# A change to a kernel

A Trainium2 kernel in Tile. Each change is traced through the code before it is run; then its result is given, and at the end why.

## The inputs

From the reference program:

~~~python
D_MODEL = 1024
BATCH = 1
SEQ = 256
DEPTH = 1
DEC_BATCH = 1
DEC_SEQ = 1024
PAST_LEN = 128
MLA_HEADS = 16
QK_NOPE = 64
QK_ROPE = 32
V_DIM = 64
Q_LORA = 384
KV_LORA = 256
ROPE_THETA = 10000.0
DIL_CONFIGS = ((128, 1), (512, 4), (2048, 16))
DIL_HEADS_PER_GROUP = 4
DIL_HEADS = DIL_HEADS_PER_GROUP * len(DIL_CONFIGS)
DIL_HEAD_DIM = 64
D_FF = 2816
CONV_WIDTH = 3
Q_BLOCK = 128
EPS = 1e-6
IN_SPLITS = (Q_LORA, KV_LORA, QK_ROPE, 3 * DIL_HEADS * DIL_HEAD_DIM, D_MODEL, D_MODEL)
IN_COLS = Q_LORA + KV_LORA + QK_ROPE + 3 * DIL_HEADS * DIL_HEAD_DIM + 2 * D_MODEL
kernel_name = 'hybrid_mla_dilated_convffn_adaln_encoder'
_drawn_inputs = setup_inputs
def setup_inputs(seed: int = 0) -> dict:
    key = jax.random.key(seed)
    ks = jax.random.split(key, 24)
    f32 = jnp.float32
    def nrm(k, shape, fan_in):
        return jax.random.normal(k, shape, f32) * (fan_in ** -0.5)
    def gain(k, shape):
        return 1.0 + 0.05 * jax.random.normal(k, shape, f32)
    L = DEPTH
    return {
        'x_prompt': jax.random.normal(ks[0], (BATCH, SEQ, D_MODEL), f32),
        'x_sample': jax.random.normal(ks[1], (DEC_BATCH, DEC_SEQ, D_MODEL), f32),
        'c_prompt': jax.random.normal(ks[2], (BATCH, D_MODEL), f32),
        'c_sample': jax.random.normal(ks[3], (DEC_BATCH, D_MODEL), f32),
        'ada_w': nrm(ks[4], (L, D_MODEL, 6 * D_MODEL), D_MODEL),
        'ada_b': 0.02 * jax.random.normal(ks[5], (L, 6 * D_MODEL), f32),
        'norm1_g': gain(ks[6], (L, D_MODEL)),
        'w_in': nrm(ks[7], (L, D_MODEL, IN_COLS), D_MODEL),
        'q_norm_g': gain(ks[8], (L, Q_LORA)),
        'kv_norm_g': gain(ks[9], (L, KV_LORA)),
        'w_uq': nrm(ks[10], (L, Q_LORA, MLA_HEADS * (QK_NOPE + QK_ROPE)), Q_LORA),
        'w_ukv': nrm(ks[11], (L, KV_LORA, MLA_HEADS * (QK_NOPE + V_DIM)), KV_LORA),
        'p_a': nrm(ks[12], (L, MLA_HEADS * V_DIM, D_MODEL), MLA_HEADS * V_DIM),
        'p_b': nrm(ks[13], (L, DIL_HEADS_PER_GROUP * DIL_HEAD_DIM, D_MODEL), DIL_HEADS_PER_GROUP * DIL_HEAD_DIM),
        'w_out': nrm(ks[14], (L, D_MODEL, D_MODEL), D_MODEL),
        'norm2_g': gain(ks[15], (L, D_MODEL)),
        'w_up': nrm(ks[16], (L, D_MODEL, 2 * D_FF), D_MODEL),
        'conv_w': nrm(ks[17], (L, CONV_WIDTH, D_FF), CONV_WIDTH),
        'conv_b': 0.02 * jax.random.normal(ks[18], (L, D_FF), f32),
        'w_down': nrm(ks[19], (L, D_FF, D_MODEL), D_FF),
        'normf_g': gain(ks[20], (D_MODEL,)),
    }
def setup_inputs(seed=0):
    import zlib
    import numpy as np
    out = dict(_drawn_inputs(seed))
    spreads = {}
    factors = {'norm1_g': 2.966, 'q_norm_g': 8.0, 'kv_norm_g': 6.303, 'conv_b': 6.439, 'norm2_g': 3.683}
    for name, (base, spread) in spreads.items():
        noise = np.random.default_rng([zlib.crc32(name.encode()), seed]).standard_normal(out[name].shape)
        drawn = base * np.exp(spread * noise) if base else spread * noise
        out[name] = __import__('jax').numpy.asarray(drawn.astype(out[name].dtype))
    for name, factor in factors.items():
        out[name] = (out[name] * factor).astype(out[name].dtype)
    return out
~~~

## The kernel

This version passes the check below. Parts that the changes do not touch are left out, as marked.

~~~python
from contextlib import ExitStack
import concourse.bass as bass
import concourse.tile as tile
from concourse import mybir
from concourse.masks import make_identity
from concourse._compat import with_exitstack
F32 = mybir.dt.float32
F32R = mybir.dt.float32r
AF = mybir.ActivationFunctionType
ALU = mybir.AluOpType
AX = mybir.AxisListType
PSUM = bass.MemoryType.PSUM
P = 128
D = 1024
KD = D // P
SS = 1024
SP = 256
T = SS + SP
NT = T // P
NS = SS // P
CH = ((0, 512), (512, 512), (1024, 256))
REQ = (0, 0, 1)
EPS = 1e-6
QLR, KVL = 384, 256
NH = 16
DFF = 2816
NF = DFF // P
OFF_KV = QLR
OFF_KR = QLR + KVL
OFF_D = OFF_KR + 32
OFF_GA = OFF_D + 2304
OFF_GB = OFF_GA + D
STEP_S = (1, 4, 8)
STEP_P = (1, 2, 2)
MSCALE = 96 ** -0.5
# ... lines 36 to 45 left out
):
# ... lines 47 to 49 left out
    def mk(pool, shape, dt=F32, tag=None, bufs=None):
        count[0] += 1
        kw = {}
        if bufs is not None:
            kw["bufs"] = bufs
        return pool.tile(shape, dt, name=f"{tag or 't'}_{count[0]}", tag=tag or f"u{count[0]}", **kw)
    def open_pool(name, side=None, space=None):
        kw = dict(space=space) if space is not None else dict(side=side)
        cm = tc.tile_pool(name=name, bufs=1, reuse_waits="tile", **kw)
        return cm, cm.__enter__()
    def close_pool(cm):
        cm[0].__exit__(None, None, None)
    def f32(ap):
        return ap.bitcast(F32)
    def dve_tt(out, a, b, op):
        nc.vector.tensor_tensor(out=out, in0=a, in1=b, op=op)
    def pool_tt(out, a, b, op):
        nc.gpsimd.tensor_tensor(out=out, in0=a, in1=b, op=op)
    def sub_dve(out, a, h):
        dve_tt(out, a, f32(h), ALU.subtract)
    def sub_pool(out, a, h):
        pool_tt(out, a, f32(h), ALU.subtract)
    def mm3(ps, wh, wl, xh, xl):
        n = len(wh)
        for k in range(n):
            nc.tensor.matmul(ps, lhsT=wh[k], rhs=xh[k], start=(k == 0), stop=False)
            nc.tensor.matmul(ps, lhsT=wh[k], rhs=xl[k], start=False, stop=False)
        for k in range(n):
            nc.tensor.matmul(ps, lhsT=wl[k], rhs=xh[k], start=False, stop=(k == n - 1))
    const = ctx.enter_context(tc.tile_pool(name="const", bufs=1, side="left"))
    dram = ctx.enter_context(tc.tile_pool(name="dram", bufs=1, space=bass.MemoryType.DRAM))
# ... lines 81 to 90 left out
    gt_d = dram.tile([2, KD, 2, P], F32, name="gt_d")
    ga_d = dram.tile([KD, P, T], F32, name="ga_d")
    mb_d = dram.tile([KD, P, T], F32, name="mb_d")
    st_d = dram.tile([2, 3, 2, 2, T], F32, name="st_d")
    wt_d = dram.tile([2, 3, 2, T], F32, name="wt_d")
    kr_d = dram.tile([2, 33, T], F32R, name="kr_d")
    v_d = dram.tile([KD, P, NT, 2, 2, 64], F32R, name="v_d")
    m_d = dram.tile([NH, T], F32R, name="m_d")
    qr_d = dram.tile([2, 4 * P, T], F32R, name="qr_d")
    oa_d = dram.tile([KD, P, T], F32, name="oa_d")
    z_d = dram.tile([KD, 2, T], F32, name="z_d")
    rz_d = dram.tile([KD, 2, T], F32, name="rz_d")
    x2_d = dram.tile([NT, P, D], F32, name="x2_d")
    def x_rows(i):
        return xs[i * P:(i + 1) * P, :] if i < NS else xp[(i - NS) * P:(i - NS + 1) * P, :]
    def newton(y, v, t, tt, ts):
        tt(t, y, y, ALU.mult)
        tt(t, t, v, ALU.mult)
        ts(out=t, in0=t, scalar1=-0.5, scalar2=1.5, op0=ALU.mult, op1=ALU.add)
        tt(y, y, t, ALU.mult)
    def rstd_small(pool, ssq, n, scale, tag):
        v = mk(pool, [P, n], tag=tag + "v", bufs=2)
        s = mk(pool, [P, n], tag=tag + "s", bufs=2)
        y = mk(pool, [P, n], tag=tag + "y", bufs=2)
        nc.vector.tensor_scalar(out=v, in0=ssq, scalar1=scale, scalar2=EPS, op0=ALU.mult, op1=ALU.add)
        nc.scalar.activation(out=s, in_=v, func=AF.Sqrt)
        nc.vector.reciprocal(out=y, in_=s)
        newton(y, v, s, dve_tt, nc.vector.tensor_scalar)
        return y
    def ada_chunk(c, load, bank, tile_):
        ps = [bank() for _ in range(2)]
# ... lines 122 to 137 left out
    def gain_cols(dst, s_, v0, half):
        hs = slice(4 * half, 4 * half + 4)
        for r in range(2):
            nc.vector.scalar_tensor_tensor(out=dst[:, hs, r], in0=modT[:, KD * s_ + 4 * half:KD * s_ + 4 * half + 4, r], scalar=1.0,
                                           in1=vecT[:, v0 + 4 * half:v0 + 4 * half + 4], op0=ALU.add, op1=ALU.mult)
    def gate_rows(w, s_, bank, tile_):
        ps = bank()
        nc.tensor.transpose(ps[0:2 * KD, 0:P], modT[:, KD * s_:KD * s_ + KD, :].rearrange("p k r -> p (k r)"), ident)
        t = tile_()
        nc.vector.tensor_copy(t[0:2 * KD, 0:P], ps[0:2 * KD, 0:P])
        nc.sync.dma_start(out=gt_d[w].rearrange("k r p -> (k r) p"), in_=t[0:2 * KD, 0:P])
    def modulate(tpool, ps, n, scale, shift, dst_h, dst_l, tag="modt", bufs=3):
        t = mk(tpool, [P, 512], tag=tag, bufs=bufs)
        nc.scalar.activation(out=t[:, 0:n], in_=ps, func=AF.Identity, scale=scale, bias=shift)
        nc.vector.tensor_copy(dst_h, t[:, 0:n])
        sub_pool(dst_l, t[:, 0:n], dst_h)
    def load_w(pool, src, m, kn, bufs, tag="w"):
        kt = src.shape[0] // P
        wh, wl = [], []
        for k0 in range(0, kt, kn):
            n = min(kn, kt - k0)
            raw = mk(pool, [P, kn, m], tag=tag + "r", bufs=bufs[0])
            nc.sync.dma_start(out=raw[:, 0:n, :], in_=src[k0 * P:(k0 + n) * P, :].rearrange("(k p) m -> p k m", p=P))
            h = mk(pool, [P, kn, m], F32R, tag=tag + "h", bufs=bufs[1])
            lo = mk(pool, [P, kn, m], F32R, tag=tag + "l", bufs=bufs[2])
            nc.scalar.copy(out=h[:, 0:n, :], in_=raw[:, 0:n, :])
            sub_pool(lo[:, 0:n, :], raw[:, 0:n, :], h[:, 0:n, :])
            wh += [h[:, k, :] for k in range(n)]
            wl += [lo[:, k, :] for k in range(n)]
        return wh, wl
# ... lines 168 to 171 left out
    def bankA():
        return mk(psA[1], [P, 512], tag="tr", bufs=8)
# ... lines 174 to 195 left out
        c0, n = CH[c]
# ... lines 197 to 217 left out
    for c, (c0, n) in enumerate(CH):
# ... lines 219 to 235 left out
    WB = (2, 4, 4)
# ... lines 237 to 239 left out
    def rtile(dt=F32):
        return mk(cpl, [P, T], dt, tag="R", bufs=11)
    def stile():
        return mk(cpl, [P, 512], tag="sm", bufs=6)
    def pp():
        return mk(psC[1], [P, 512], tag="pp", bufs=2)
    def cls(ap, g, i):
        if i < NS:
            v, st, base = ap[:, 0:SS], STEP_S[g], i * P
        else:
            v, st, base = ap[:, SS:T], STEP_P[g], (i - NS) * P
        if st == 1:
            return v[:, base:base + P]
        v = v.rearrange("p (i r) -> p r i", r=st)
        r, o = divmod(base, v.shape[2])
        return v[:, r, o:o + P]
    def by_class(ap, g, c):
        c0, n = CH[c]
        st = STEP_S[g] if c < 2 else STEP_P[g]
        if st == 1:
            return ap[:, c0:c0 + n]
        if c < 2:
            return ap[:, 0:SS].rearrange("p (r i) -> p i r", r=st)[:, c0 // st:(c0 + n) // st, :]
        return ap[:, SS:T].rearrange("p (r i) -> p i r", r=st)
    def natural(ap, g, c):
        st = STEP_S[g] if c < 2 else STEP_P[g]
        return ap if st == 1 else ap.rearrange("p (i r) -> p i r", r=st)
    V0 = [(0, 64)] + [(64 + P * j, P) for j in range(7)] + [(960, 64), (1024, P), (1152, P)]
    vts = []
    for g in range(3):
        col = OFF_D + 1536 + 256 * g
        wh, wl = [], []
# ... lines 272 to 333 left out
    for _ in project(0, 0, qk[0, 0]):
        pass
    for pair in range(2):
        nts = []
        for g in range(3):
# ... lines 339 to 357 left out
            for i in range(NT):
# ... lines 359 to 399 left out
                for bi, (b, off, m) in enumerate(blocks):
                    for h in range(2):
                        hs = slice(64 * h, 64 * h + 64)
                        vc = P * pair + 64 * h
                        nc.tensor.matmul(oo[h][hs, :], lhsT=vg[b][0:m, vc:vc + 64],
                                         rhs=pt[0:m, 256 * bi + P * h:256 * bi + P * h + P],
                                         start=(bi == 0), stop=(bi == len(blocks) - 1), tile_position=(0, 64 * h))
                for h in range(2):
                    hs = slice(64 * h, 64 * h + 64)
                    if h:
                        nc.vector.tensor_copy(cls(nt, g, i)[hs, :], oo[h][hs, :])
                    else:
                        nc.scalar.copy(out=cls(nt, g, i)[hs, :], in_=oo[h][hs, :])
                next(side, None)
            nts.append(nt)
            ps = pp()
            nc.tensor.transpose(ps[0:40, 0:P], stat, ident)
# ... lines 417 to 419 left out
        RW = 36
# ... lines 421 to 423 left out
        for g in range(3):
            st, sp_ = STEP_S[g], STEP_P[g]
            for s, full in ((0, mx), (1, zs)):
                ld = stile()[0:RW, 0:P] if g else full[:, 0, :]
                for h in range(2):
                    src = st_d[pair, g, s, h]
                    for d0, nb, lo_, hi, r_ in ((NS * h, NS, 0, SS, st), (32 + 2 * h, 2, SS, T, sp_)):
                        if r_ == 1:
                            nc.sync.dma_start(out=ld[d0:d0 + nb, :], in_=src[lo_:hi].rearrange("(b n) -> b n", n=P))
# ... lines 433 to 435 left out
                if g:
                    for rows_, r_ in ((slice(0, 2 * NS), st), (slice(32, RW), sp_)):
                        nc.vector.tensor_copy(full[rows_, g].rearrange("b (i r) -> b i r", r=r_),
                                              ld[rows_].rearrange("b (r i) -> b i r", r=r_))
# ... lines 440 to 445 left out
        dve_tt(zs, mx, zs, ALU.mult)
        dve_tt(lo, zs[:, 0], zs[:, 1], ALU.add)
        dve_tt(lo, lo, zs[:, 2], ALU.add)
        nc.vector.reciprocal(out=lo, in_=lo)
        for g in range(3):
            dve_tt(mx[:, g], mx[:, g], lo, ALU.mult)
            for h in range(2):
                nc.sync.dma_start(out=wt_d[pair, g, h, 0:SS].rearrange("(b n) -> b n", n=P), in_=mx[NS * h:NS * h + NS, g])
                nc.sync.dma_start(out=wt_d[pair, g, h, SS:T].rearrange("(b n) -> b n", n=P), in_=mx[32 + 2 * h:34 + 2 * h, g])
        oh, ol = rtile(F32R), rtile(F32R)
        for c, (c0, n) in enumerate(CH):
            cs_ = slice(c0, c0 + n)
            for g in range(3):
                wb = stile()
                for h in range(2):
                    nc.sync.dma_start(out=wb[64 * h:64 * h + 64, 0:n], in_=wt_d[pair, g, h, cs_].partition_broadcast(64))
                pool_tt(nts[g][:, cs_], nts[g][:, cs_], wb[:, 0:n], ALU.mult)
            dve_tt(nts[0][:, cs_], nts[0][:, cs_], nts[1][:, cs_], ALU.add)
            dve_tt(nts[0][:, cs_], nts[0][:, cs_], nts[2][:, cs_], ALU.add)
            nc.scalar.copy(out=oh[:, cs_], in_=nts[0][:, cs_])
            sub_dve(ol[:, cs_], nts[0][:, cs_], oh[:, cs_])
        obH.append(oh)
        obL.append(ol)
    if "ob" in dbg:
        for p_ in range(2):
            nc.sync.dma_start(out=dbg["ob"][p_], in_=f32(obH[p_]))
            nc.sync.dma_start(out=dbg["ob"][2 + p_], in_=f32(obL[p_]))
    def gate(col, finish):
        wh, wl = load_w(wpl, w_in[:, col:col + P], P, 4, WB)
        for c, (c0, n) in enumerate(CH):
            ps = pp()
            mm3(ps[:, 0:n], wh, wl, [t[:, c0:c0 + n] for t in hH], [t[:, c0:c0 + n] for t in hL])
            s = stile()
            nc.scalar.activation(out=s[:, 0:n], in_=ps[:, 0:n], func=AF.Sigmoid)
            finish(c, c0, n, s)
    def spare():
        return mk(psC[1], [P, 512], tag="PT", bufs=2)
    for m in range(KD):
        def put(c, c0, n, s, m=m):
            nc.sync.dma_start(out=ga_d[m, :, c0:c0 + n], in_=s[:, 0:n])
# ... lines 486 to 491 left out
    for m in range(KD):
        bh, bl = load_w(wpl, p_b[:, P * m:P * m + P], P, 4, WB)
        def fin(c, c0, n, s, m=m, bh=bh, bl=bl):
            ps = spare()
            mm3(ps[:, 0:n], bh, bl, [t[:, c0:c0 + n] for t in obH], [t[:, c0:c0 + n] for t in obL])
            dve_tt(s[:, 0:n], ps[:, 0:n], s[:, 0:n], ALU.mult)
            nc.sync.dma_start(out=mb_d[m, :, c0:c0 + n], in_=s[:, 0:n])
        gate(OFF_GB + P * m, fin)
    close_pool(psC)
    close_pool(ccm)
    if "ga" in dbg:
        nc.sync.dma_start(out=dbg["ga"], in_=ga_d)
        nc.sync.dma_start(out=dbg["mb"], in_=mb_d)
    if stop == "C":
        close_pool(wcm)
        close_pool(hcm)
        return
    lcm = open_pool("lat", "right")
    cqH = [mk(lcm[1], [P, T], F32R) for _ in range(3)]
    cqL = [mk(lcm[1], [P, T], F32R) for _ in range(3)]
    ckH = [mk(lcm[1], [P, T], F32R) for _ in range(2)]
    ckL = [mk(lcm[1], [P, T], F32R) for _ in range(2)]
    bcm = open_pool("b", "right")
    bpl = bcm[1]
    psB = open_pool("psB", space=PSUM)
    def bt_():
        return mk(bpl, [P, 512], tag="sm", bufs=8)
    def pb():
        return mk(psB[1], [P, 512], tag="pb", bufs=4)
    def latent(col, kn, width, v0, dh, dl):
        sums = [None] * 3
        raws = [mk(bpl, [P, T], tag="raw", bufs=3) for _ in range(kn)]
        for j in range(kn):
            wh, wl = load_w(wpl, w_in[:, col + P * j:col + P * j + P], P, 4, WB)
            for c, (c0, n) in enumerate(CH):
                ps = pb()
                mm3(ps[:, 0:n], wh, wl, [t[:, c0:c0 + n] for t in hH], [t[:, c0:c0 + n] for t in hL])
                nc.vector.tensor_copy(raws[j][:, c0:c0 + n], ps[:, 0:n])
                if j == 0:
                    sums[c] = mk(bpl, [P, n], tag=f"sum{c}", bufs=1)
                    nc.scalar.activation(out=sums[c], in_=ps[:, 0:n], func=AF.Square)
                else:
                    q = bt_()
                    nc.scalar.activation(out=q[:, 0:n], in_=ps[:, 0:n], func=AF.Square)
                    pool_tt(sums[c], sums[c], q[:, 0:n], ALU.add)
        ps = pb()
        for i in range(NT):
# ... lines 539 to 541 left out
        for c, (c0, n) in enumerate(CH):
            rep = pb()
            for o in range(n // P):
                dg = mk(bpl, [P, P], tag="dg", bufs=4)
                nc.vector.tensor_scalar(out=dg, in0=ident, scalar1=y[:, 4 * c + o:4 * c + o + 1], scalar2=None, op0=ALU.mult)
                nc.tensor.matmul(rep[:, P * o:P * o + P], lhsT=ones, rhs=dg, start=True, stop=True)
            for j in range(kn):
                t = bt_()
                nc.vector.scalar_tensor_tensor(out=t[:, 0:n], in0=raws[j][:, c0:c0 + n], scalar=vecT[:, v0 + j:v0 + j + 1],
# ... lines 551 to 553 left out
    SWAP = [(i + 16) % 32 for i in range(32)]
    def rope(ps, rows_, c, put, co, si, sw, h, lo):
        c0, n = CH[c]
        nc.sync.dma_start(out=co[0:rows_, 0:n], in_=rope_cos[0:rows_, c0:c0 + n])
        nc.sync.dma_start(out=si[0:rows_, 0:n], in_=rope_sin[0:rows_, c0:c0 + n])
        r = slice(0, rows_)
        nc.vector.stream_shuffle(sw[r, 0:n], ps[r, 0:n], SWAP)
        dve_tt(co[r, 0:n], ps[r, 0:n], co[r, 0:n], ALU.mult)
        pool_tt(si[r, 0:n], sw[r, 0:n], si[r, 0:n], ALU.mult)
        dve_tt(co[r, 0:n], co[r, 0:n], si[r, 0:n], ALU.add)
        nc.scalar.copy(out=h[r, 0:n], in_=co[r, 0:n])
        (sub_pool if c == 1 else sub_dve)(lo[r, 0:n], co[r, 0:n], h[r, 0:n])
        put(h, lo)
    one = bt_()
    nc.vector.memset(one[0:10, 0:P], 1.0)
    nc.sync.dma_start(out=f32(kr_d)[0, 32].rearrange("(a b) -> a b", b=P), in_=one[0:10, 0:P])
    latent(OFF_KV, 2, KVL, V_KN, ckH, ckL)
    wh, wl = load_w(bpl, w_in[:, OFF_KR:OFF_KR + 32], 32, 8, (1, 1, 1), tag="wk")
    for c, (c0, n) in enumerate(CH):
        ps = pb()
        mm3(ps[0:32, 0:n], wh, wl, [t[:, c0:c0 + n] for t in hH], [t[:, c0:c0 + n] for t in hL])
        def put(h, lo, c0=c0, n=n):
            nc.sync.dma_start(out=f32(kr_d)[0, 0:32, c0:c0 + n], in_=f32(h)[0:32, 0:n])
            nc.sync.dma_start(out=f32(kr_d)[1, 0:32, c0:c0 + n], in_=f32(lo)[0:32, 0:n])
        rope(ps, 32, c, put, bt_(), bt_(), bt_(), *[mk(bpl, [P, 512], F32R, tag=t, bufs=2) for t in ("rh", "rl")])
    latent(0, 3, QLR, V_QN, cqH, cqL)
    close_pool(hcm)
    close_pool(psB)
    close_pool(bcm)
    mcm = open_pool("m", "left")
    mpl = mcm[1]
    psM = open_pool("psM", space=PSUM)
    okeep = {}
    def mi():
        return mk(psM[1], [P, 512], tag="mi", bufs=2)
    def ms(dt=F32, tag="ms", bufs=2):
        return mk(mpl, [P, 512], dt, tag=tag, bufs=bufs)
    qts = {}
    kts = {}
    vts = {}
    accs = {}
    def value_load(p_):
        vts[p_] = mk(mpl, [P, NT, 2, 2, 64], F32R, tag="V", bufs=2)
        nc.sync.dma_start(out=f32(vts[p_]), in_=f32(v_d)[p_])
    def project_pair(p_, what):
        src, xh, xl, dst, bufs = (w_uq, cqH, cqL, qts, 4) if what == "q" else (w_ukv, ckH, ckL, kts, 3)
        wh, wl = load_w(wpl, src[:, P * p_:P * p_ + P], P, 3, WB)
        ts_ = [[mk(mpl, [P, T], F32R, tag=what + s, bufs=bufs) for s in "HL"] for _ in range(2)]
        for c0, n in CH:
            ps = mi()
            mm3(ps[:, 0:n], wh, wl, [t[:, c0:c0 + n] for t in xh], [t[:, c0:c0 + n] for t in xl])
            nc.scalar.copy(out=ts_[0][0][:, c0:c0 + n], in_=ps[:, 0:n])
            sub_dve(ts_[0][1][:, c0:c0 + n], ps[:, 0:n], ts_[0][0][:, c0:c0 + n])
            yield
        for s in range(2):
            nc.sync.dma_start(out=f32(ts_[1][s])[0:64, :], in_=f32(ts_[0][s])[64:128, :])
        for hh in range(2):
            h = 2 * p_ + hh
            for s in range(2):
                if what == "q":
                    nc.sync.dma_start(out=f32(ts_[hh][s])[64:96, :], in_=f32(qr_d)[s, 32 * h:32 * h + 32, :])
                else:
                    e = 33 - s
                    nc.sync.dma_start(out=f32(ts_[hh][s])[64:64 + e, :], in_=f32(kr_d)[s, 0:e])
            dst[h] = ts_[hh]
    def row_max(h):
        qh, ql = qts[h]
        kh = kts[h][0]
        m2 = mk(mpl, [P, NS, 2], tag="m2", bufs=2)
        nm = mk(mpl, [P, NT], tag="nm", bufs=2)
        for i in range(NT):
            a = qh[0:96, P * i:P * i + P]
            if i < NS:
                for c in range(2):
                    ps = mi()
                    nc.tensor.matmul(ps, lhsT=a, rhs=kh[0:96, 512 * c:512 * c + 512], start=True, stop=True)
                    nc.vector.reduce_max(out=m2[:, i, c:c + 1], in_=ps, axis=AX.X)
                    yield
            else:
                ps = mi()
                nc.tensor.matmul(ps[:, 0:256], lhsT=a, rhs=kh[0:96, SS:T], start=True, stop=True)
                nc.vector.reduce_max(out=nm[:, i:i + 1], in_=ps[:, 0:256], axis=AX.X)
        yield
        dve_tt(nm[:, 0:NS], m2[:, :, 0], m2[:, :, 1], ALU.max)
        ps = mi()
        nc.tensor.transpose(ps[0:NT, 0:P], nm, ident)
        mr = mk(mpl, [NT, P], F32R, tag="mr", bufs=2)
        nc.scalar.activation(out=mr, in_=ps[0:NT, 0:P], func=AF.Copy, scale=-1.0)
        nc.sync.dma_start(out=f32(m_d)[h].rearrange("(i q) -> i q", q=P), in_=f32(mr))
        nc.sync.dma_start(out=f32(ql)[96:97, :], in_=f32(m_d)[h:h + 1, :])
        yield
    def soft(ps):
        p_, ph, pl = ms(tag="p", bufs=3), ms(F32R, "ph", 3), ms(F32R, "pl", 3)
        nc.scalar.activation(out=p_, in_=ps, func=AF.Exp, scale=MSCALE)
        nc.scalar.activation(out=ph, in_=ps, func=AF.Exp, scale=MSCALE)
        sub_dve(pl, p_, ph)
        return p_, ph, pl
    def finish_o(o, h, c0, n):
        hh = h % 2
        hs = slice(64 * hh, 64 * hh + 64)
        keep = h // 2 == KD - 1
        t = (okeep["o"][:, c0:c0 + n] if keep else ms()[:, 0:n])[hs]
        nc.scalar.copy(out=t, in_=o[0:64, 0:n])
        dve_tt(t, o[64:128, 0:n], t, ALU.add)
        if not keep:
            nc.sync.dma_start(out=oa_d[h // 2, hs, c0:c0 + n], in_=t)
    def row_sums(p2):
        for c0, n in CH:
            zb = mi()
            for g in range(2):
                nc.tensor.matmul(zb[32 * g:32 * g + 32, 0:n], lhsT=ones[:, 0:32], rhs=accs[2 * p2 + g][:, c0:c0 + n],
                                 start=True, stop=True, tile_position=(0, 32 * g))
            zr = ms()
            nc.scalar.copy(out=zr[0:64, 0:n], in_=zb[0:64, 0:n])
            for g in range(2):
                nc.sync.dma_start(out=z_d[p2, g:g + 1, c0:c0 + n], in_=zr[32 * g:32 * g + 1, 0:n])
            yield
        zc = mk(mpl, [P, 20], tag="zc", bufs=2)
        nc.sync.dma_start(out=zc, in_=z_d[p2].rearrange("g (a b) -> (g a) b", b=20))
        nc.vector.reciprocal(out=zc, in_=zc)
        nc.sync.dma_start(out=rz_d[p2].rearrange("g (a b) -> (g a) b", b=20), in_=zc)
    def attend(h, side, slots):
        qh, ql = qts[h]
        kh, kl = kts[h]
        v = vts[h // 2]
        hh = h % 2
        acc = accs[h] = mk(mpl, [P, T], tag="acc", bufs=3)
        o = [mk(psM[1], [P, 512], tag="O", bufs=2) for _ in range(2)]
        done = [0.0, 0]
        def fill():
            done[0] += slots / 15.0
            while done[1] < done[0]:
                done[1] += 1
                next(side, None)
        def scores(kt, ps, c0, n):
            ks = slice(P * kt, P * kt + P)
            cs_ = slice(c0, c0 + n)
            nc.tensor.matmul(ps, lhsT=kh[0:96, ks], rhs=qh[0:96, cs_], start=True, stop=False)
            nc.tensor.matmul(ps, lhsT=kl[0:96, ks], rhs=qh[0:96, cs_], start=False, stop=False)
            nc.tensor.matmul(ps, lhsT=kh[0:97, ks], rhs=ql[0:97, cs_], start=False, stop=True)
        def values(kt, pair_):
            for c in range(2):
                _, ph, pl = pair_[c]
                w = v[:, kt, hh].rearrange("p s d -> p (s d)")
                nc.tensor.matmul(o[c], lhsT=w, rhs=ph, start=(kt == 0), stop=False)
                nc.tensor.matmul(o[c], lhsT=w, rhs=pl, start=False, stop=(kt == NS - 1))
        pend = None
        for kt in range(NS):
            got = []
            for c in range(2):
                ps = mk(psM[1], [P, 512], tag="S", bufs=4)
                scores(kt, ps, 512 * c, 512)
                e = soft(ps)
                a = acc[:, 512 * c:512 * c + 512]
                if kt == 0:
                    nc.gpsimd.tensor_scalar(out=a, in0=e[0], scalar1=1.0, scalar2=1.0, op0=ALU.mult, op1=ALU.mult)
                else:
                    pool_tt(a, a, e[0], ALU.add)
                got.append(e)
                fill()
            if pend is not None:
                values(kt - 1, pend)
            pend = got
        ps = mk(psM[1], [P, 512], tag="S", bufs=4)
        for j in range(2):
            scores(NS + j, ps[:, 256 * j:256 * j + 256], SS, 256)
        e = soft(ps)
        pool_tt(acc[:, SS:T], e[0][:, 0:256], e[0][:, 256:512], ALU.add)
        values(NS - 1, pend)
        for c in range(2):
            finish_o(o[c], h, 512 * c, 512)
        op = mk(psM[1], [P, 512], tag="O", bufs=2)
        for j in range(2):
            for q in range(2):
                nc.tensor.matmul(op[:, 0:256], lhsT=v[:, NS + j, hh].rearrange("p s d -> p (s d)"),
                                 rhs=e[1 + q][:, 256 * j:256 * j + 256], start=(j == 0 and q == 0), stop=(j == 1 and q == 1))
        finish_o(op, h, SS, 256)
        for _ in side:
            pass
    def chain(*gens):
        for g_ in gens:
            yield from g_
    def pb():
        return mk(psM[1], [P, 512], tag="S", bufs=4)
    def values_out(q):
        wh, wl = load_w(wpl, w_ukv[:, 1024 + 256 * q:1280 + 256 * q], 256, 2, WB)
        for i in range(NT):
            t = slice(P * i, P * i + P)
            ps = pb()
            mm3(ps[:, 0:256], [a[:, t] for a in ckH], [a[:, t] for a in ckL], wh, wl)
            s = ps[:, 0:256].rearrange("p (r h d) -> p r h d", r=2, h=2)
            vt = ms(F32R, "ph" if i % 2 else "pl", 3).rearrange("p (r h s d) -> p r h s d", r=2, h=2, s=2)
            nc.scalar.copy(out=vt[:, :, :, 0, :], in_=s)
            dve_tt(vt[:, :, :, 1, :], s, f32(vt[:, :, :, 0, :]), ALU.subtract)
            nc.sync.dma_start(out=f32(v_d)[2 * q:2 * q + 2, :, i].rearrange("r p h s d -> p r (h s d)"),
                              in_=f32(vt).rearrange("p r h s d -> p r (h s d)"))
    def rope_q(j):
        wh, wl = load_w(wpl, w_uq[:, 1024 + P * j:1024 + P * j + P], P, 3, WB)
        for c, (c0, n) in enumerate(CH):
            ps = pb()
            mm3(ps[:, 0:n], wh, wl, [t[:, c0:c0 + n] for t in cqH], [t[:, c0:c0 + n] for t in cqL])
            def put(h, lo):
                for s, t in enumerate((h, lo)):
                    nc.sync.dma_start(out=f32(qr_d)[s, P * j:P * j + P, c0:c0 + n], in_=f32(t)[:, 0:n])
            rope(ps, P, c, put, ms(tag="p", bufs=3), mk(mpl, [P, T], tag="acc", bufs=3), ms(), ms(F32R, "ph", 3), ms(F32R, "pl", 3))
    def run(gen):
        for _ in gen:
            pass
    values_out(0)
    run(project_pair(0, "k"))
    rope_q(0)
    values_out(1)
    run(project_pair(0, "q"))
    rope_q(1)
    run(row_max(0))
    values_out(2)
    rope_q(2)
    values_out(3)
    rope_q(3)
    value_load(0)
    def prep(k, c, pool, stage, dst):
        c0, n = CH[c]
        cs_ = slice(c0, c0 + n)
        h, lo = dst(), dst()
        oaH[c][k], oaL[c][k] = h, lo
        if k == KD - 1:
            t = okeep["o"][:, cs_]
            if c == 0:
                dve_tt(t, t, okeep["z"][:, cs_], ALU.mult)
        else:
            t, rz = [mk(pool, [P, 512], tag=stage, bufs=4)[:, 0:n] for _ in range(2)]
            nc.sync.dma_start(out=t, in_=oa_d[k, :, cs_])
            for g in range(2):
                nc.sync.dma_start(out=rz[64 * g:64 * g + 64, :], in_=rz_d[k, g, cs_].partition_broadcast(64))
            dve_tt(t, t, rz, ALU.mult)
        nc.scalar.copy(out=h, in_=t)
        (sub_dve if k == KD - 1 else sub_pool)(lo, t, h)
    def x0():
        return mk(opl, [P, 512], F32R, tag="x0", bufs=2 * KD)
    def prep_some(ks):
        for k in ks:
            prep(k, 0, opl, "or", x0)
            yield
    pa_w = {}
    def pa_load(m):
        pa_w[m] = load_w(wpl, p_a[:, P * m:P * m + P], P, 4, WB)
    def pa_some(ms_):
        for m in ms_:
            pa_load(m)
            yield
    if "cqH" in dbg:
        for j in range(3):
            nc.sync.dma_start(out=dbg["cqH"][j], in_=f32(cqH[j]))
        for j in range(2):
            nc.sync.dma_start(out=dbg["ckH"][j], in_=f32(ckH[j]))
        nc.sync.dma_start(out=dbg["kr"], in_=f32(kr_d)[:, 0:32])
        nc.sync.dma_start(out=dbg["qr"], in_=f32(qr_d))
        nc.sync.dma_start(out=dbg["gt"], in_=gt_d)
        nc.sync.dma_start(out=dbg["mod"][0], in_=modT[:, 24:32, :])
        nc.sync.dma_start(out=dbg["mod"][1], in_=g2)
    if stop == "B":
        close_pool(psM)
        close_pool(mcm)
        close_pool(lcm)
        close_pool(wcm)
        return
    oaH, oaL = [[None] * KD for _ in CH], [[None] * KD for _ in CH]
    for h in range(NH):
        p2 = h // 2
        gens, slots = [], 0
        if h % 2 == 0:
            if p2 + 1 < KD:
                value_load(p2 + 1)
            gens.append(row_max(h + 1))
            slots += 18
            if p2:
                gens.append(row_sums(p2 - 1))
                slots += 3
            if p2 + 1 < KD:
                gens.append(project_pair(p2 + 1, "q"))
                slots += 3
        elif p2 + 1 < KD:
            gens.append(project_pair(p2 + 1, "k"))
            gens.append(row_max(h + 1))
            slots += 21
        if h == NH - 2:
            close_pool(lcm)
            ocm = open_pool("oa", "right")
            opl = ocm[1]
            okeep["o"] = mk(opl, [P, T], tag="o7", bufs=1)
            gens.append(prep_some(range(KD - 2)))
            slots += KD - 2
        if h == NH - 1:
            gens += [pa_some((0,)), prep_some((KD - 2,)), pa_some((1,))]
            slots += 3
        attend(h, chain(*gens), slots)
    okeep["z"] = mk(mpl, [P, T], tag="acc", bufs=3)
    for c0, n in CH:
        zb = mk(psM[1], [P, 512], tag="S", bufs=4)
        for g in range(2):
            nc.tensor.matmul(zb[64 * g:64 * g + 64, 0:n], lhsT=ones[:, 0:64], rhs=accs[NH - 2 + g][:, c0:c0 + n],
                             start=True, stop=True, tile_position=(0, 64 * g))
        nc.vector.reciprocal(out=okeep["z"][:, c0:c0 + n], in_=zb[:, 0:n])
        if c0 == 0:
            prep(KD - 1, 0, opl, "or", x0)
        else:
            o7 = okeep["o"][:, c0:c0 + n]
            dve_tt(o7, o7, okeep["z"][:, c0:c0 + n], ALU.mult)
    close_pool(psM)
    close_pool(mcm)
    if "oa" in dbg:
        nc.sync.dma_start(out=dbg["oa"], in_=oa_d)
        nc.sync.dma_start(out=dbg["rz"], in_=rz_d)
    if stop == "M":
        close_pool(ocm)
        close_pool(wcm)
        return
    ucm = open_pool("mh", "left")
    upl = ucm[1]
    def chunk_set(c):
        return [mk(upl, [P, CH[c][1]], F32R, tag=f"R{c}", bufs=2 * KD) for _ in range(KD)]
    ecm = open_pool("e", "right")
    epl = ecm[1]
    psE = open_pool("psE", space=PSUM)
    def mm3_part(ps, w, x, ks, first, last):
        (wh, wl), (xh, xl) = w, x
        for k in ks:
            nc.tensor.matmul(ps, lhsT=wh[k], rhs=xh[k], start=first and k == ks[0], stop=False)
            nc.tensor.matmul(ps, lhsT=wh[k], rhs=xl[k], start=False, stop=False)
        for k in ks:
            nc.tensor.matmul(ps, lhsT=wl[k], rhs=xh[k], start=False, stop=last and k == ks[-1])
    mgH, mgL = [chunk_set(c) for c in range(3)], [chunk_set(c) for c in range(3)]
    def merge(ms_, c):
        c0, n = CH[c]
        cs_ = slice(c0, c0 + n)
        pss = [mk(psE[1], [P, 512], tag="pe", bufs=8)[:, 0:n] for _ in ms_]
        x = (oaH[c], oaL[c])
        if len(ms_) > 1:
            for m, ps in zip(ms_, pss):
                mm3_part(ps, pa_w[m], x, range(KD - 1), True, False)
            for m, ps in zip(ms_, pss):
                mm3_part(ps, pa_w[m], x, range(KD - 1, KD), False, True)
        else:
            mm3_part(pss[0], pa_w[ms_[0]], x, range(KD), True, True)
        for m, ps in zip(ms_, pss):
# ... lines 899 to 901 left out
            dve_tt(ga, ps, ga, ALU.mult)
            pool_tt(ga, ga, mb, ALU.add)
            nc.scalar.copy(out=mgH[c][m], in_=ga)
            sub_dve(mgL[c][m], ga, mgH[c][m])
    merge((0, 1), 0)
    for m in range(2, KD):
        pa_load(m)
        merge((m,), 0)
        for c in (1, 2):
            ks = (m - 2, m + 4) if m < 4 else (m - 2,)
            for k in ks:
                prep(k, c, opl, "or", lambda: mk(epl, [P, CH[c][1]], F32R))
    for m in range(KD):
        pa_load(m)
        for c in (1, 2):
            merge((m,), c)
    close_pool(psE)
    close_pool(ecm)
    fcm = open_pool("f", "right")
    fpl = fcm[1]
    psF = open_pool("psF", space=PSUM)
    wo = []
    for hf in range(2):
        fs = slice(512 * hf, 512 * hf + 512)
        hi, lo = [], []
        for k in range(KD):
# ... lines 928 to 931 left out
            (sub_pool if k % 2 else sub_dve)(l_, raw, h_)
            hi.append(h_)
            lo.append(l_)
        wo.append((hi, lo))
    h2H, h2L = [], []
    gts = {}
    def out_half(c, i, hf, x2):
        c0, n = CH[c]
        t0 = c0 + P * i
        tsl = slice(P * i, P * i + P)
        fs = slice(512 * hf, 512 * hf + 512)
        x = mk(opl, [P, 512], tag="or", bufs=4)
        nc.sync.dma_start(out=x, in_=x_rows(t0 // P)[:, fs])
        ps = mk(psF[1], [P, 512], tag="o", bufs=4)
        mm3(ps, [a[:, tsl] for a in mgH[c]], [a[:, tsl] for a in mgL[c]], *wo[hf])
        dve_tt(x2[:, fs], ps, gts[REQ[c]][:, fs], ALU.mult)
        pool_tt(x2[:, fs], x2[:, fs], x, ALU.add)
    def out_norm(c, i, x2):
        nc.sync.dma_start(out=x2_d[CH[c][0] // P + i], in_=x2)
        ssq = mk(fpl, [P, 1], tag="ssq", bufs=4)
        junk = mk(fpl, [P, D], tag="junk", bufs=1)
        nc.scalar.activation(out=junk, in_=x2, func=AF.Square, accum_out=ssq)
        y = rstd_small(fpl, ssq, 1, 1.0 / D, "rf")
        nc.scalar.activation(out=x2, in_=x2, func=AF.Copy, scale=y)
    def second(c, x2s):
        c0, n = CH[c]
        r = REQ[c]
        h2H.append(chunk_set(c))
        h2L.append(chunk_set(c))
        for k in range(KD):
            ps = mk(psF[1], [P, 512], tag="tr", bufs=4)
            for i in range(n // P):
                nc.tensor.transpose(ps[:, i * P:(i + 1) * P], x2s[i][:, k * P:(k + 1) * P], ident)
            modulate(opl, ps[:, 0:n], n, g2[:, k, r:r + 1], modT[:, 3 * KD + k, r:r + 1], h2H[c][k], h2L[c][k], "or", 4)
            yield
    def x2_tile():
        return mk(fpl, [P, D], tag="x2", bufs=5)
    side = iter(())
    for c, (c0, n) in enumerate(CH):
        nt = n // P
        if c != 1:
            gt1 = mk(opl, [P, T], tag="o7", bufs=1)[:, 0:D]
            nc.sync.dma_start(out=gt1.rearrange("p (k n) -> p k n", k=KD), in_=gt_d[0, :, REQ[c], :].partition_broadcast(P))
            gts[REQ[c]] = gt1
# ... lines 976 to 983 left out
        else:
            for i in range(nt):
                x2s.append(x2_tile())
                for hf in range(2):
                    out_half(c, i, hf, x2s[i])
                    if i == 0 and hf == 0:
                        for _ in side:
                            pass
                out_norm(c, i, x2s[i])
        side = second(c, x2s)
    for _ in side:
        pass
    close_pool(psF)
    close_pool(fcm)
    close_pool(ocm)
    close_pool(wcm)
    if "x2" in dbg:
        nc.sync.dma_start(out=dbg["x2"], in_=x2_d)
# ... lines 1002 to 1005 left out
    if stop == "F":
        close_pool(ucm)
        return
    gcm = open_pool("g", "right")
    gpl = gcm[1]
    psG = open_pool("psG", space=PSUM)
    acc = [mk(gpl, [P, D]) for _ in range(NT)]
    gt2 = [mk(gpl, [P, D]) for _ in range(2)]
    for r in range(2):
        nc.sync.dma_start(out=gt2[r].rearrange("p (k n) -> p k n", k=KD), in_=gt_d[1, :, r, :].partition_broadcast(P))
    def premix(i):
        x2 = mk(gpl, [P, D], tag="dr", bufs=2)
        nc.sync.dma_start(out=x2, in_=x2_d[i])
        pool_tt(acc[i], acc[i], gt2[0 if i < NS else 1], ALU.mult)
        dve_tt(acc[i], acc[i], x2, ALU.add)
    def final_norm(tiles, ssq):
        y = rstd_small(gpl, ssq, len(tiles), 1.0 / D, "rg")
        for j, (i, o) in enumerate(tiles):
            nc.scalar.activation(out=o, in_=o, func=AF.Copy, scale=y[:, j:j + 1])
            nc.sync.dma_start(out=out_s[i * P:(i + 1) * P, :] if i < NS else out_p[(i - NS) * P:(i - NS + 1) * P, :], in_=o)
    NCH = NF // 2
    for ch in range(NCH):
        acts, downs = [], []
        for f in (2 * ch, 2 * ch + 1):
            u = mk(psG[1], [P, 1536], tag="u", bufs=1)
            g_ = mk(psG[1], [P, 1536], tag="gv", bufs=1)
            for dst, col in ((u, P * f), (g_, DFF + P * f)):
                wh, wl = load_w(gpl, w_up[:, col:col + P], P, 4, (2, 4, 5))
                for c, (c0, n) in enumerate(CH):
                    mm3(dst[:, c0:c0 + n], wh, wl, h2H[c], h2L[c])
# ... lines 1036 to 1093 left out
_NAMES = ["x_sample", "x_prompt", "c_sample", "c_prompt", "ada_w", "ada_b", "norm1_g", "w_in", "q_norm_g", "kv_norm_g",
          "w_uq", "w_ukv", "p_a", "p_b", "w_out", "norm2_g", "w_up", "conv_w", "conv_b", "w_down", "normf_g"]
_OUTS = [("out_0_dram", (SP, D)), ("out_1_dram", (SS, D))]
def _constants():
# ... lines 1098 to 1102 left out
    cos = np.tile(np.concatenate([cos, cos]), (4, 1)).astype(f)
    sin = np.tile(np.concatenate([-sin, sin]), (4, 1)).astype(f)
    slopes = f(2.0) ** (f(-8.0) * np.arange(1, 13, dtype=f) / f(12))
    p = np.arange(P)[:, None]
    def table(dist, ok, g, dil):
        s = slopes[4 * g:4 * g + 4, None, None]
        return np.where(ok[None], f(8) * (-s * (dist[None] * dil).astype(f)), f(-1e30)).astype(f)
# ... lines 1110 to 1137 left out
def kernel(**inputs):
# ... lines 1139 to 1145 left out
    args = [nc.dram_tensor(k, a.shape, _mybir.dt.from_np(a.dtype), kind="ExternalInput").ap() for k, a in arrays.items()]
    for name, shape in _OUTS:
        args.append(nc.dram_tensor(name, shape, _mybir.dt.from_np(_np.dtype("float32")), kind="ExternalOutput").ap())
# ... lines 1149 to 1151 left out
    got = r.results[0]
    return got["out_0_dram"].reshape(1, SP, D), got["out_1_dram"].reshape(1, SS, D)
~~~

## The check

Each version is built for the chip and then run in the instruction-level simulator with its race detector on. The run must end, and the outputs must be finite and agree with the reference within bounds. A version can fail by a data race, a semaphore race, a deadlock, NaN or inf, wrong values, a read of memory that it has not written, or a refusal by the build. The simulator fills memory that was never written with NaN and refuses most reads of bytes that still belong to an earlier tile. Tile gives a tile its slot at its first write; tiles of one tag take their slots in the order in which the code first writes them, while other ready work may be reordered; a deadlock over slots is found when the kernel is built.

## Change 1, to the kernel above

~~~diff
--- before.py
+++ after.py
@@ -584,6 +584,7 @@
     mpl = mcm[1]
     psM = open_pool("psM", space=PSUM)
     okeep = {}
+    LEAD = 3500
     def mi():
         return mk(psM[1], [P, 512], tag="mi", bufs=2)
     def ms(dt=F32, tag="ms", bufs=2):
@@ -601,10 +602,16 @@
         ts_ = [[mk(mpl, [P, T], F32R, tag=what + s, bufs=bufs) for s in "HL"] for _ in range(2)]
         for c0, n in CH:
             ps = mi()
-            mm3(ps[:, 0:n], wh, wl, [t[:, c0:c0 + n] for t in xh], [t[:, c0:c0 + n] for t in xl])
+            kn = len(xh)
+            for k in range(kn):
+                for w, x in ((wh, xh), (wh, xl), (wl, xh)):
+                    nc.tensor.matmul(ps[:, 0:n], lhsT=w[k], rhs=x[k][:, c0:c0 + n], start=(k == 0 and w is wh and x is xh),
+                                     stop=(k == kn - 1 and w is wl))
+                if k < kn - 1:
+                    yield 3 * n
             nc.scalar.copy(out=ts_[0][0][:, c0:c0 + n], in_=ps[:, 0:n])
             sub_dve(ts_[0][1][:, c0:c0 + n], ps[:, 0:n], ts_[0][0][:, c0:c0 + n])
-            yield
+            yield 3 * n
         for s in range(2):
             nc.sync.dma_start(out=f32(ts_[1][s])[0:64, :], in_=f32(ts_[0][s])[64:128, :])
         for hh in range(2):
@@ -628,12 +635,12 @@
                     ps = mi()
                     nc.tensor.matmul(ps, lhsT=a, rhs=kh[0:96, 512 * c:512 * c + 512], start=True, stop=True)
                     nc.vector.reduce_max(out=m2[:, i, c:c + 1], in_=ps, axis=AX.X)
-                    yield
+                    yield 512
             else:
                 ps = mi()
                 nc.tensor.matmul(ps[:, 0:256], lhsT=a, rhs=kh[0:96, SS:T], start=True, stop=True)
                 nc.vector.reduce_max(out=nm[:, i:i + 1], in_=ps[:, 0:256], axis=AX.X)
-        yield
+                yield 256
         dve_tt(nm[:, 0:NS], m2[:, :, 0], m2[:, :, 1], ALU.max)
         ps = mi()
         nc.tensor.transpose(ps[0:NT, 0:P], nm, ident)
@@ -641,7 +648,8 @@
         nc.scalar.activation(out=mr, in_=ps[0:NT, 0:P], func=AF.Copy, scale=-1.0)
         nc.sync.dma_start(out=f32(m_d)[h].rearrange("(i q) -> i q", q=P), in_=f32(mr))
         nc.sync.dma_start(out=f32(ql)[96:97, :], in_=f32(m_d)[h:h + 1, :])
-        yield
+        ready.add(h)
+        yield 0
     def soft(ps):
         p_, ph, pl = ms(tag="p", bufs=3), ms(F32R, "ph", 3), ms(F32R, "pl", 3)
         nc.scalar.activation(out=p_, in_=ps, func=AF.Exp, scale=MSCALE)
@@ -667,69 +675,65 @@
             nc.scalar.copy(out=zr[0:64, 0:n], in_=zb[0:64, 0:n])
             for g in range(2):
                 nc.sync.dma_start(out=z_d[p2, g:g + 1, c0:c0 + n], in_=zr[32 * g:32 * g + 1, 0:n])
-            yield
+            yield 4 * n
         zc = mk(mpl, [P, 20], tag="zc", bufs=2)
         nc.sync.dma_start(out=zc, in_=z_d[p2].rearrange("g (a b) -> (g a) b", b=20))
         nc.vector.reciprocal(out=zc, in_=zc)
         nc.sync.dma_start(out=rz_d[p2].rearrange("g (a b) -> (g a) b", b=20), in_=zc)
-    def attend(h, side, slots):
-        qh, ql = qts[h]
-        kh, kl = kts[h]
-        v = vts[h // 2]
-        hh = h % 2
-        acc = accs[h] = mk(mpl, [P, T], tag="acc", bufs=3)
-        o = [mk(psM[1], [P, 512], tag="O", bufs=2) for _ in range(2)]
-        done = [0.0, 0]
-        def fill():
-            done[0] += slots / 15.0
-            while done[1] < done[0]:
-                done[1] += 1
-                next(side, None)
-        def scores(kt, ps, c0, n):
+    class Head:
+        def __init__(self, h):
+            self.h, self.hh = h, h % 2
+            self.q, self.k, self.v = qts[h], kts[h], vts[h // 2]
+            self.acc = accs[h] = mk(mpl, [P, T], tag="acc", bufs=3)
+            self.o = None
+        def scores(self, ps, kt, c0, n):
+            (qh, ql), (kh, kl) = self.q, self.k
             ks = slice(P * kt, P * kt + P)
             cs_ = slice(c0, c0 + n)
             nc.tensor.matmul(ps, lhsT=kh[0:96, ks], rhs=qh[0:96, cs_], start=True, stop=False)
             nc.tensor.matmul(ps, lhsT=kl[0:96, ks], rhs=qh[0:96, cs_], start=False, stop=False)
             nc.tensor.matmul(ps, lhsT=kh[0:97, ks], rhs=ql[0:97, cs_], start=False, stop=True)
-        def values(kt, pair_):
-            for c in range(2):
-                _, ph, pl = pair_[c]
-                w = v[:, kt, hh].rearrange("p s d -> p (s d)")
-                nc.tensor.matmul(o[c], lhsT=w, rhs=ph, start=(kt == 0), stop=False)
-                nc.tensor.matmul(o[c], lhsT=w, rhs=pl, start=False, stop=(kt == NS - 1))
-        pend = None
-        for kt in range(NS):
+        def w(self, kt):
+            return self.v[:, kt, self.hh].rearrange("p s d -> p (s d)")
+        def step(self, kt, fill):
             got = []
+            if kt == NS:
+                ps = mk(psM[1], [P, 512], tag="S", bufs=4)
+                for j in range(2):
+                    self.scores(ps[:, 256 * j:256 * j + 256], NS + j, SS, 256)
+                e = soft(ps)
+                pool_tt(self.acc[:, SS:T], e[0][:, 0:256], e[0][:, 256:512], ALU.add)
+                fill()
+                return [e]
             for c in range(2):
                 ps = mk(psM[1], [P, 512], tag="S", bufs=4)
-                scores(kt, ps, 512 * c, 512)
+                self.scores(ps, kt, 512 * c, 512)
                 e = soft(ps)
-                a = acc[:, 512 * c:512 * c + 512]
+                a = self.acc[:, 512 * c:512 * c + 512]
                 if kt == 0:
                     nc.gpsimd.tensor_scalar(out=a, in0=e[0], scalar1=1.0, scalar2=1.0, op0=ALU.mult, op1=ALU.mult)
                 else:
                     pool_tt(a, a, e[0], ALU.add)
                 got.append(e)
                 fill()
-            if pend is not None:
-                values(kt - 1, pend)
-            pend = got
-        ps = mk(psM[1], [P, 512], tag="S", bufs=4)
-        for j in range(2):
-            scores(NS + j, ps[:, 256 * j:256 * j + 256], SS, 256)
-        e = soft(ps)
-        pool_tt(acc[:, SS:T], e[0][:, 0:256], e[0][:, 256:512], ALU.add)
-        values(NS - 1, pend)
-        for c in range(2):
-            finish_o(o[c], h, 512 * c, 512)
-        op = mk(psM[1], [P, 512], tag="O", bufs=2)
-        for j in range(2):
-            for q in range(2):
-                nc.tensor.matmul(op[:, 0:256], lhsT=v[:, NS + j, hh].rearrange("p s d -> p (s d)"),
-                                 rhs=e[1 + q][:, 256 * j:256 * j + 256], start=(j == 0 and q == 0), stop=(j == 1 and q == 1))
-        finish_o(op, h, SS, 256)
-        for _ in side:
-            pass
+            return got
+        def values(self, kt, es):
+            if kt == NS:
+                op = mk(psM[1], [P, 512], tag="O", bufs=2)
+                for j in range(2):
+                    for q in range(2):
+                        nc.tensor.matmul(op[:, 0:256], lhsT=self.w(NS + j), rhs=es[0][1 + q][:, 256 * j:256 * j + 256],
+                                         start=(j == 0 and q == 0), stop=(j == 1 and q == 1))
+                finish_o(op, self.h, SS, 256)
+                return
+            if kt == 0:
+                self.o = [mk(psM[1], [P, 512], tag="O", bufs=2) for _ in range(2)]
+            for c in range(2):
+                nc.tensor.matmul(self.o[c], lhsT=self.w(kt), rhs=es[c][1], start=(kt == 0), stop=False)
+                nc.tensor.matmul(self.o[c], lhsT=self.w(kt), rhs=es[c][2], start=False, stop=(kt == NS - 1))
+                if kt == NS - 1:
+                    finish_o(self.o[c], self.h, 512 * c, 512)
+    ready = set()
     def chain(*gens):
         for g_ in gens:
             yield from g_
@@ -793,14 +797,14 @@
     def prep_some(ks):
         for k in ks:
             prep(k, 0, opl, "or", x0)
-            yield
+            yield 1000
     pa_w = {}
     def pa_load(m):
         pa_w[m] = load_w(wpl, p_a[:, P * m:P * m + P], P, 4, WB)
     def pa_some(ms_):
         for m in ms_:
             pa_load(m)
-            yield
+            yield 1000
     if "cqH" in dbg:
         for j in range(3):
             nc.sync.dma_start(out=dbg["cqH"][j], in_=f32(cqH[j]))
@@ -818,35 +822,53 @@
         close_pool(wcm)
         return
     oaH, oaL = [[None] * KD for _ in CH], [[None] * KD for _ in CH]
+    def tail_pools():
+        nonlocal opl, ocm
+        close_pool(lcm)
+        ocm = open_pool("oa", "right")
+        opl = ocm[1]
+        okeep["o"] = mk(opl, [P, T], tag="o7", bufs=1)
+        yield 0
+    ocm = opl = None
+    def stream():
+        for p_ in range(KD):
+            yield from row_max(2 * p_ + 1)
+            if p_:
+                yield from row_sums(p_ - 1)
+            if p_ + 1 < KD:
+                yield from project_pair(p_ + 1, "q")
+                yield from project_pair(p_ + 1, "k")
+                yield from row_max(2 * p_ + 2)
+            else:
+                yield from tail_pools()
+                yield from prep_some(range(KD - 2))
+                yield from pa_some((0,))
+                yield from prep_some((KD - 2,))
+                yield from pa_some((1,))
+    per = (36 * 256 * 2 + 4 * T + 15 * T) / 34
+    todo = stream()
+    state = [LEAD, 0.0]
+    def fill():
+        state[0] += per
+        while state[1] < state[0]:
+            c = next(todo, None)
+            if c is None:
+                return
+            state[1] += c
+    pend = None
     for h in range(NH):
-        p2 = h // 2
-        gens, slots = [], 0
-        if h % 2 == 0:
-            if p2 + 1 < KD:
-                value_load(p2 + 1)
-            gens.append(row_max(h + 1))
-            slots += 18
-            if p2:
-                gens.append(row_sums(p2 - 1))
-                slots += 3
-            if p2 + 1 < KD:
-                gens.append(project_pair(p2 + 1, "q"))
-                slots += 3
-        elif p2 + 1 < KD:
-            gens.append(project_pair(p2 + 1, "k"))
-            gens.append(row_max(h + 1))
-            slots += 21
-        if h == NH - 2:
-            close_pool(lcm)
-            ocm = open_pool("oa", "right")
-            opl = ocm[1]
-            okeep["o"] = mk(opl, [P, T], tag="o7", bufs=1)
-            gens.append(prep_some(range(KD - 2)))
-            slots += KD - 2
-        if h == NH - 1:
-            gens += [pa_some((0,)), prep_some((KD - 2,)), pa_some((1,))]
-            slots += 3
-        attend(h, chain(*gens), slots)
+        while h not in ready:
+            state[1] += next(todo)
+        if h % 2 == 0 and h // 2 + 1 < KD:
+            value_load(h // 2 + 1)
+        hd = Head(h)
+        for kt in range(NS + 1):
+            es = hd.step(kt, fill)
+            if pend is not None:
+                pend[0].values(pend[1], pend[2])
+            pend = (hd, kt, es)
+    pend[0].values(pend[1], pend[2])
+    run(todo)
     okeep["z"] = mk(mpl, [P, T], tag="acc", bufs=3)
     for c0, n in CH:
         zb = mk(psM[1], [P, 512], tag="S", bufs=4)
~~~

### Trace

1. Hunks in order.
- `LEAD = 3500`: a new Python constant.
- `project_pair`: `mm3` is replaced by an inline loop that yields between k steps; PSUM tag `mi`, tags qH/qL (4 slots) and kH/kL (3).
- `row_max`: yields now carry costs, and `ready.add(h)` is new.
- `row_sums`: yields `4 * n`; reads `accs`, writes `z_d` and `rz_d`.
- `attend` becomes `Head` with `step` and `values`; tags S, O, acc, p, ph, pl.
- `prep_some` and `pa_some` yield 1000.
- The driver has one generator `stream()` for all pairs, paced by `fill()`; `pend` crosses heads; pools are swapped in `tail_pools`.

2. Does the inline matmul loop still form one accumulation group? For kn=3 the start flag is set only at k=0 with wh and xh. The stop flag is set only at k=2 with wl. The `mi` tile stays open across yields, but the stream is sequential, so no other `mi` user enters between. The one group in that bank stays intact. Closed.

3. Is `ready` defined before `run(row_max(0))`? `ready = set()` stands before `chain`, ahead of that call, so head 0 is ready. `ocm = opl = None` gives the `nonlocal` names a binding in the enclosing function. Closed.

4. Does `pend` across heads break tags? At `kt == NS` one ph/pl set is made, then head h+1 step 0 makes two, which is three with bufs=3. `values(NS)` allocates `op`, then `values(0)` allocates the next two O tiles, in written order. In mid-head, two pending sets and two new ones exceed three slots, but the second new one waits only for `values(kt-1)`, whose operands already exist. No cycle.

5. `value_load(h // 2 + 1)` now precedes `values(NS)` of head h-1, the last reader of the V slot being reused. The DMA waits for that matmul. The matmul needs only es, V of its own pair and an O slot freed by `finish_o`, and none of these wait on the new V. No cycle.

6. Stream costs. `row_max` is 16·512 + 2·256 + 0 = 8704. `project_pair` q is 9·1280 = 11520 and k is 6·1280 = 7680. `row_sums` is 4·1280 = 5120. Pair 0 costs 8704+11520+7680+8704 = 36608. Each pair from 1 to 6 costs 41728.

The credit is `per = (36 * 256 * 2 + 4 * T + 15 * T) / 34` = 42752/34 = 1257.41 per fill. A head has 16+1 = 17 fills, so a pair earns 42752. The stream therefore gains 1024 per pair on the heads, besides LEAD and the 5120 that pair 0 does not spend. Nothing caps that gain. `while h not in ready` only pushes the stream forward and never holds it back.

7. Question: does `row_sums(p_ - 1)` ever come before head 2p_-1 has finished its `acc`? It begins when state[1] = 45312 + 41728·(p_-1) falls below state[0] = 3500 + 1257.41·N.
- p_=1: 45312. Fill 33 gives 44994 and fill 34 gives 46252. Fill 34 is head 1's last, after the `pool_tt` on `SS:T`. Good.
- p_=2: 87040. Fill 66 gives 86489 and fill 67 gives 87747. Fill 67 is head 3 kt=7, c=1; chunk 0 (columns 0:512) is final since c=0. Its 2048 takes state[1] to 89088, above fill 68's 89004, so chunk 1 comes later. Good.
- p_=3: 128768. Fill 100 (129241) is head 5 kt=7, c=0, and `pool_tt(a, a, e[0], ALU.add)` precedes `fill()`. Chunk 0 is final. Chunk 1 comes at fill 102. Good.

8. p_=4: 170496. Fill 132 gives 169478 and fill 133 gives 170736. Head 7 owns fills 120 to 136, so 133 is its 14th: kt=6, c=1. The matmul on `accs[2 * p2 + g][:, c0:c0 + n]` for chunk 0 is written before head 7 adds kt=7. Dependencies follow code order, so the read takes a sum that lacks 128 of 1024 keys. The later `pool_tt` merely waits for the read. The denominator for head 7, queries 0 to 511, is finite but short. That alone is a value fault.

9. Can the lead reach columns 1024:1280, which only the `kt == NS` step writes?
- p_=5: start 212224, chunk 0 at fill 166 (212230), then 214272. Chunk 1 comes at fill 168 (214745), then 216320. Fill 169 gives 216003, so chunk 2 waits for fill 170, the last of head 9, after its write. That chunk is still written.
- p_=6: start 253952. Fill 199 gives 253725 and fill 200 gives 254982, so chunk 0 goes there and state[1] is 256000. Fill 201 gives 256240: chunk 1, then 258048. Fill 202 gives 257497, no. Fill 203 gives 258755: chunk 2.

Head 11 owns fills 188 to 204. Fill 203 is its 16th, kt=7, c=1. The line `pool_tt(self.acc[:, SS:T], ...)` belongs to its 17th fill and has not been written in code. So the matmul with `rhs=accs[11][:, 1024:1280]` reads columns that no instruction has written in this tile. With bufs=3 the slot was head 8's, so its bytes still belong to that earlier tile. Reordering cannot help, because the later write is ordered behind this read.

10. p_=7 repeats it: start 295680, chunk 0 at fill 233 (296477), chunk 1 at 234 (297734 against 297728), chunk 2 at 236 (300249 against 299776). Head 13 owns 222 to 238, so 236 is kt=7, c=0, again before its `SS:T` write.

11. Does a deadlock at build come sooner? For kH/kL, the second tile of pair 7 takes the slot of k12. Project k of p_=6 ends at 278272, fill 219, while head 12 runs to fill 221. The DMA waits for head 12's remaining scores. Those need S slots and k12, not k15, so no cycle shows. For acc, head 2p+1 needs the slot of head 2p-2, and `row_sums(p-1)` is written earlier. The q slots: project q of pair 7 starts at 259072, fill 204, after head 11's last scores. No cycle.

12. `tail_pools` closes lcm at 300800, fill 237, after every read of cqH and ckH is written; `okeep["o"]` exists before head 14's first `finish_o`. `prep` of k=6 comes after heads 12 and 13 have written `oa_d`. Closed.

13. Ranking: the short denominators from p_=4 would show only in the final comparison. The read at fill 203 of an unwritten part of `acc` is certain and is refused during the run. Forecast: the simulator stops on `row_sums(5)`, chunk 2, reading another tile's bytes. Wrong values are the alternative if that read were let through.

Verdict before the run: it reads memory that it has not written, or goes out of bounds (chance of passing: 3 in 100).

### Result

The version read memory that it had not written, or went out of bounds.

~~~text
RuntimeError: Attempt to read data for sbuf tensor acc_2810_12345 (id: 1718) accessed memory that's potentially conflicting with
  - acc_2483_11248 (line 55, id: 1510)
~~~

## Trying a fix

Step 9 found this fault: by its count `acc_2810_12345` (id 1718) is head 11's `acc`, read at `SS:T` by `row_sums(5)`, and `acc_2483_11248` (line 55, id 1510) is head 8's, still owning those bytes. Steps 8 and 10 need the same written-order gate.

~~~diff
--- before.py
+++ after.py
@@ -704,4 +704,5 @@
                 e = soft(ps)
                 pool_tt(self.acc[:, SS:T], e[0][:, 0:256], e[0][:, 256:512], ALU.add)
+                summed.add(self.h)
                 fill()
                 return [e]
@@ -735,4 +736,5 @@
                     finish_o(self.o[c], self.h, 512 * c, 512)
     ready = set()
+    summed = set()
     def chain(*gens):
         for g_ in gens:
@@ -835,4 +837,6 @@
             yield from row_max(2 * p_ + 1)
             if p_:
+                while 2 * p_ - 1 not in summed:
+                    yield
                 yield from row_sums(p_ - 1)
             if p_ + 1 < KD:
~~~

A bare `yield` gives None, so `fill()` returns until head 2p_-1 has its last `acc` write in code. The `ready` loop never meets None: heads through 2p_+1 are ready at that gate. Held credit brings bursts at fills 136, 170, 204 and 238; the last opens `tail_pools` one fill later, before head 14. Head 2p_+1 still takes its `acc` slot after the sums. A slot deadlock or a later fault remains the smaller risk. Chance of passing: 85 in 100.

The patched version passed the check.

The pass confirms that the gate on `summed` closes the fault; it does not prove the short sums of step 8, and no chip ran the patched version. It cures the order. It gives up legal early chunks of `row_sums`, and side work pauses there. The gate also holds back at fills 67 and 100, until 68 and 102. The surplus of `per` over the stream's cost remains and could be mended too.

## Why change 1 failed

The deciding rule, from the code and the check's rules: a read takes what earlier code wrote. Tile orders a later write behind the read and does not supply it to the read. Before the change, `attend(h, ...)` had written all of a head's `acc` before the next head's list could hold `row_sums(p2 - 1)`, so no pacing could pass it. A chip would be harmed too: by the code, denominators use stale or incomplete sums (not run).

The trace in hindsight. Step 9 decided it, on the arithmetic of step 6. The run bears it out, and with it step 11's finding that no build deadlock came first. Step 8's short denominators are a second fault by the arithmetic, which the message does not show. The patched version lacks it as well, since `row_sums` there is written only after both heads of the pair have their last `acc` write.

To carry over. When side work moves from per-head lists to one cost-paced stream, sum credit against cost over all pairs, the unequal first one included. Check that each reader such as `row_sums` still follows its producer's last write in code order, and gate it on that write where the pacing does not ensure that order.
